# A change to a kernel

A Trainium2 kernel in raw Bass. Each change is traced through the code before it is run; then its result is given, and at the end why.

## The inputs

From the reference program:

~~~python
D_MODEL = 1024
BATCH = 1
SEQ = 256
DEPTH = 1
DEC_BATCH = 1
DEC_SEQ = 1024
PAST_LEN = 512
GRID_W = 64
HEAD_DIM = 64
N_Q_HEADS = 8
N_KV_HEADS = 2
Q_GROUP = N_Q_HEADS // N_KV_HEADS
ATTN_Q_W = N_Q_HEADS * HEAD_DIM
ATTN_KV_W = N_KV_HEADS * HEAD_DIM
Q_BLOCK = 128
ROPE_THETA = 10000.0
DN_HEADS = 8
DN_DK = 64
DN_DV = 64
DN_QK_W = DN_HEADS * DN_DK
DN_V_W = DN_HEADS * DN_DV
DN_CONV = 5
DN_CHUNK = 64
D_FF = -(-8 * D_MODEL // (3 * 256)) * 256
EPS = 1e-6
IN_WIDTHS = (ATTN_Q_W, ATTN_KV_W, ATTN_KV_W, DN_QK_W, DN_QK_W, DN_V_W, DN_V_W,
             2 * DN_HEADS, 2 * DN_HEADS, D_MODEL, D_MODEL)
IN_W = sum(IN_WIDTHS)
kernel_name = 'hybrid_gqa_gdn_prefix_diffusion_step'
_drawn_inputs = setup_inputs
def setup_inputs(seed: int = 0) -> dict:
    key = jax.random.key(seed)
    ks = jax.random.split(key, 32)
    nrm = lambda k, shape, s: jax.random.normal(k, shape, jnp.float32) * s
    dt = jax.random.uniform(ks[13], (DEPTH, 2, DN_HEADS), jnp.float32, 0.001, 0.1)
    return {
        'x_prompt': nrm(ks[0], (BATCH, SEQ, D_MODEL), 1.0),
        'x_sample': nrm(ks[1], (DEC_BATCH, DEC_SEQ, D_MODEL), 1.0),
        'cache_k': nrm(ks[2], (DEC_BATCH, DEPTH, PAST_LEN, N_KV_HEADS, HEAD_DIM), 1.0),
        'cache_v': nrm(ks[3], (DEC_BATCH, DEPTH, PAST_LEN, N_KV_HEADS, HEAD_DIM), 1.0),
        'state_fwd': nrm(ks[4], (DEC_BATCH, DEPTH, DN_HEADS, DN_DK, DN_DV), 0.1),
        'state_bwd': nrm(ks[5], (DEC_BATCH, DEPTH, DN_HEADS, DN_DK, DN_DV), 0.1),
        'c': nrm(ks[6], (DEC_BATCH, D_MODEL), 1.0),
        'c_ctx': nrm(ks[7], (D_MODEL,), 1.0),
        'w_ada': nrm(ks[8], (DEPTH, D_MODEL, 6 * D_MODEL), 0.5 * D_MODEL ** -0.5),
        'b_ada': nrm(ks[9], (DEPTH, 6 * D_MODEL), 0.02),
        'norm1_g': 1.0 + nrm(ks[10], (DEPTH, D_MODEL), 0.1),
        'w_in': nrm(ks[11], (DEPTH, D_MODEL, IN_W), D_MODEL ** -0.5),
        'q_norm_g': 1.0 + nrm(ks[12], (DEPTH, HEAD_DIM), 0.1),
        'k_norm_g': 1.0 + nrm(ks[14], (DEPTH, HEAD_DIM), 0.1),
        'conv_w': nrm(ks[15], (DEPTH, DN_CONV, 2 * DN_QK_W + DN_V_W), DN_CONV ** -0.5),
        'a_log': jnp.log(jax.random.uniform(ks[16], (DEPTH, 2, DN_HEADS), jnp.float32, 1.0, 16.0)),
        'dt_bias': jnp.log(jnp.expm1(dt)),
        'dn_norm_g': 1.0 + nrm(ks[17], (DEPTH, DN_DV), 0.1),
        'w_pa': nrm(ks[18], (DEPTH, ATTN_Q_W, D_MODEL), ATTN_Q_W ** -0.5),
        'w_pb': nrm(ks[19], (DEPTH, DN_V_W, D_MODEL), DN_V_W ** -0.5),
        'w_o': nrm(ks[20], (DEPTH, D_MODEL, D_MODEL), D_MODEL ** -0.5),
        'norm2_g': 1.0 + nrm(ks[21], (DEPTH, D_MODEL), 0.1),
        'w_gate': nrm(ks[22], (DEPTH, D_MODEL, D_FF), D_MODEL ** -0.5),
        'w_up': nrm(ks[23], (DEPTH, D_MODEL, D_FF), D_MODEL ** -0.5),
        'w_down': nrm(ks[24], (DEPTH, D_FF, D_MODEL), D_FF ** -0.5),
    }
def setup_inputs(seed=0):
    import zlib
    import numpy as np
    out = dict(_drawn_inputs(seed))
    spreads = {}
    factors = {'cache_k': 8.0,
     'cache_v': 8.0,
     'state_fwd': 8.0,
     'state_bwd': 28.817,
     'q_norm_g': 8.0,
     'dn_norm_g': 5.401}
    for name, (base, spread) in spreads.items():
        noise = np.random.default_rng([zlib.crc32(name.encode()), seed]).standard_normal(out[name].shape)
        drawn = base * np.exp(spread * noise) if base else spread * noise
        out[name] = jnp.asarray(drawn.astype(out[name].dtype))
    for name, factor in factors.items():
        out[name] = (out[name] * factor).astype(out[name].dtype)
    return out
~~~

## The kernel

This version passes the check below. Parts that the changes do not touch are left out, as marked.

~~~python
from contextlib import ExitStack
import numpy as np
import concourse.bass as bass
from concourse import mybir
F32 = mybir.dt.float32
F32R = mybir.dt.float32r
I32 = mybir.dt.int32
ACT = mybir.ActivationFunctionType
ALU = mybir.AluOpType
AX_X = mybir.AxisListType.X
P = 128
D = 1024
KT = D // P
CTX, LAT = 256, 1024
T = CTX + LAT
NT = T // P
GN = 320
# ... lines 18 to 22 left out
NH = 8
CONV = 5
EPS = 1e-6
CONV_TILES = 12
REST_TILES = 26
IN_TILES = CONV_TILES + REST_TILES
ADA1 = 2 * KT
ADA2 = 4 * KT
PADDED = T + 8
HT = T // 2
FILL0 = CONV_TILES + ADA2 // 2
FILL_TILES = IN_TILES - FILL0
def segments(lo, hi):
# ... lines 36 to 38 left out
    if hi > CTX:
        out.append((max(lo, CTX), hi, 1))
    return out
def ada_and_norm(nc, io, keep, h_hi, h_lo):
    with ExitStack() as ctx:
        sb = lambda n, s, d=F32: ctx.enter_context(nc.sbuf_tensor(n, s, d))
        sem = lambda n: ctx.enter_context(nc.semaphore(n))
        CH, SLOTS, XB_, HR = ADA1 // 4, 3, 5, 5
        x = sb("x_rows", [P, NT, D])
# ... lines 48 to 59 stand in the diff
        col_ps = ctx.enter_context(nc.psum_tensor("ada_col_ps", [P, 512], F32))
        x_ps = [ctx.enter_context(nc.psum_tensor(f"x_ps{i}", [P, 512], F32)) for i in range(XB_)]
# ... lines 62 to 64 left out
        ada_done, row_ready, cols_done, mod_ready, scale_ready = sem("ada_done"), sem("row_ready"), sem("cols_done"), sem("mod_ready"), sem("scale_ready")
# ... lines 66 to 69 left out
        bg_ps, bg_rows, bg_cols = sem("bg_ps"), sem("bg_rows_ready"), sem("bg_cols")
        mod, mod_s = keep["mod"], keep["mod_scale"]
        block = ctx.enter_context(nc.Block())
        TAPS = ((0, 3), (3, 5), (5, 8), (8, 10))
# ... lines 74 to 78 left out
        span = lambda b: (TAPS[b][0] * P, TAPS[b][1] * P)
# ... lines 80 to 87 left out
        def _(sp):
            for dst, src in ((c_raw, "c_t"), (b_ada, "b_ada"), (gains, "gains"), (keep["ident"], "ident")):
                sp.dma_start(dst[:], io[src]).then_inc(small_in, 16)
            for c in range(CH):
                if c >= SLOTS:
# ... lines 93 to 98 stand in the diff
            b, m = ORDER[n]
            eng.wait_ge(hi_ready, n + 1)
            lo0 = span(b)[0]
            e = nc.gpsimd if low_by(n) == "pool" else nc.vector
            for lo, hi, s in parts(b):
                last = e.tensor_tensor(h_lo[s][:, m, lo - HT * s:hi - HT * s], hf[:, n % HR, lo - lo0:hi - lo0], h_hi[s][:, m, lo - HT * s:hi - HT * s].bitcast(F32), ALU.subtract)
# ... lines 105 to 111 left out
        def _(act):
# ... lines 113 to 123 left out
            for c in range(CH):
                act.wait_ge(ada_done, c + 1)
                nc.scalar.activation(rows[:, 512 * c:512 * c + 512], ada_ps[c % 2][0:2, :], ACT.Copy).then_inc(row_ready, 1)
            act.wait_ge(bg_in, 16)
            nc.scalar.activation(bg_hi[:], bg_raw[:], ACT.Copy).then_inc(bg_split, 1)
            act.wait_ge(scale_ready, 1)
            def high(n):
                b, m = ORDER[n]
                if affine_by(n) == "act":
                    if n >= HR:
                        wait_low(act, n - HR)
                    act.wait_ge(xt_ready, n + 1)
                    t0, t1 = span(b)
# ... lines 137 to 147 left out
        def _(pe):
# ... lines 149 to 156 left out
            def turn(n):
                b, m = ORDER[n]
                pe.wait_ge(x_scaled, TAPS[b][1])
                if n >= XB_:
                    wait_affine(pe, n - XB_)
                for j in range(*TAPS[b]):
                    at = (j - TAPS[b][0]) * P
                    last = nc.tensor.transpose(x_ps[n % XB_][:, at:at + P], x[:, j, m * P:(m + 1) * P], keep["ident"][:])
                last.then_inc(xt_ready, 1)
            def beta_gate(n):
# ... lines 167 to 169 left out
                if m == 0 and b >= 2:
                    pe.wait_ge(bg_rows, b - 1)
# ... lines 172 to 182 left out
                last = nc.tensor.transpose(col_ps[:, 2 * t:2 * t + 2], rows[:, t * P:(t + 1) * P], keep["ident"][0:2, 0:2])
            last.then_inc(cols_done, 1)
# ... lines 185 to 188 left out
            for b in range(len(TAPS)):
                pe.wait_ge(bg_rows, b + 1)
# ... lines 191 to 197 stand in the diff
            dve.wait_ge(sumsq_done, NT)
            nc.vector.tensor_scalar(ss[:, 1], ss[:, 0], 1.0 / D, EPS, ALU.mult, ALU.add).then_inc(rms_step, 1)
# ... lines 200 to 205 left out
            nc.vector.tensor_tensor(bg_lo[:], bg_raw[:], bg_hi[:].bitcast(F32), ALU.subtract).then_inc(bg_split, 1)
            dve.wait_ge(cols_done, 1)
            nc.vector.tensor_tensor(mod[:, 0:ADA1], col_ps[:, 0:2 * ADA1].rearrange("p (t c) -> p t c", c=2), b_ada[:, 0:ADA1].unsqueeze(2).to_broadcast([P, ADA1, 2]), ALU.add).then_inc(mod_ready, 1)
            dve.wait_ge(mod_ready, 1)
            nc.vector.scalar_tensor_tensor(mod_s[:, 0], mod[:, 8:16], 1.0, gains[:, 0].unsqueeze(2).to_broadcast([P, KT, 2]), ALU.add, ALU.mult).then_inc(scale_ready, 1)
            dve.wait_ge(scale_ready, 1)
            def affine(n):
                b, m = ORDER[n]
                if n >= HR:
                    wait_low(dve, n - HR)
                dve.wait_ge(xt_ready, n + 1)
                t0, t1 = span(b)
                for lo, hi, seg in segments(t0, t1):
                    last = nc.vector.tensor_scalar(hf[:, n % HR, lo - t0:hi - t0], x_ps[n % XB_][:, lo - t0:hi - t0], mod_s[:, 0, m, seg:seg + 1], mod[:, m, seg:seg + 1], ALU.mult, ALU.add)
                last.then_inc(hf_of["dve"], 1)
# ... lines 221 to 227 stand in the diff
                if n >= 2 and low_by(n - 2) == "dve":
                    low(dve, n - 2)
                if n % KT == 5 and n > KT:
                    gate_rows(n // KT - 1)
            gate_rows(len(TAPS) - 1)
            dve.wait_ge(bg_cols, 1)
            nc.vector.tensor_copy(keep["bg"][:], col_ps[:, 0:NT * 32].rearrange("p (j n) -> p j n", n=32))
def split_product(nc, out, w_hi, w_lo, a_hi, a_lo, ks, first=True, last=True):
    for n, k in enumerate(ks):
        for q, (w, a) in enumerate(((w_hi, a_hi), (w_hi, a_lo), (w_lo, a_hi))):
            ins = nc.tensor.matmul(out, w(k), a(k), start=(first and n == 0 and q == 0), stop=(last and n == len(ks) - 1 and q == 2))
    return ins
def in_projection(nc, io, keep, tab, h_hi, h_lo):
    with ExitStack() as ctx:
# ... lines 242 to 250 stand in the diff
        conv_w = sb("conv_w_sb", [P, CONV_TILES, CONV])
        conv_now = sb("conv_w_now", [P, 2, CONV])
# ... lines 253 to 265 left out
        ps = [ctx.enter_context(nc.psum_tensor(f"proj_ps{i}", [P, 512], F32)) for i in range(8)]
        sq = lambda j: acc[:, j % 2, 0:1024]
        qn = lambda j: padded[:, j % 2, 0:512]
        row_ps, col_ps, ada_ps = ps[4:7], ps[6], ps[7]
# ... lines 270 to 273 left out
        w_in = keep["w_in_sems"]
        stored = [sem("stored0"), sem("stored1")]
        hi_ready, lo_ready, group_done = sem("w_hi_ready"), sem("w_lo_ready"), sem("group_done")
# ... lines 277 to 282 left out
        rows_done, squared, summed, rooted, inverse, rows_scaled, v_rows, cols_done, cols_out = (
            sem(n) for n in ("rows_done", "squared", "summed", "rooted", "inverse", "rows_scaled", "v_rows", "cols_done", "cols_out"))
# ... lines 285 to 291 left out
        LAST = FILL0 - 1
# ... lines 293 to 302 left out
        def _(sp):
# ... lines 304 to 307 left out
            sp.dma_start(wr[:], io["w_ada"][ADA1:ADA1 + 2].rearrange("u p k n -> p u k n")).then_inc(ada_in, 16)
            def conv(i, first):
                for p in range(2):
                    t = 2 * i + p
                    sp.wait_ge(lo_ready, t + 1)
                    sp.dma_start(raw[:, p], io["w_in"][bass.ds(t + 2, 1)].rearrange("o p k n -> p (o k) n")).then_inc(w_in[p], 16)
                    if first and p == 1:
                        for part, h in enumerate((h_hi, h_lo)):
                            sp.dma_start(io["h_late"][part], h[1][:].bitcast(F32)).then_inc(h_kept, 16)
# ... lines 317 to 319 left out
                    sp.dma_start(dst[:, CTX:T], stage[:, p, CTX + 4:T + 4]).then_inc(stored[p], 16)
            def load_tile(j):
                if j >= 2:
                    sp.wait_ge(rows_done, j - 1)
# ... lines 324 to 332 stand in the diff
                        sp.dma_start(io["g_rows"][d].rearrange("j h n -> (j h) n"), gr[:, d]).then_inc(g_out, 16)
                    for p in range(2):
# ... lines 335 to 338 left out
                if t < LAST:
                    sp.wait_ge(ada_lo, a + 1)
                    sp.dma_start(wr[:], io["w_ada"][ADA1 + 2 * a + 2:ADA1 + 2 * a + 4].rearrange("u p k n -> p u k n")).then_inc(ada_in, 16)
# ... lines 342 to 345 left out
                sp.dma_start(dst[:, CTX:T], stage[:, t % 2, CTX:T]).then_inc(stored[t % 2], 16)
            phases(sp, conv, rest)
            for p in range(2):
                sp.wait_ge(stored[p], 32 * (FILL0 // 2))
            sp.wait_ge(h_kept, 32)
            sp.wait_ge(g_out, 32)
        def evacuate(copy, g, t, p, conv, done):
            pieces = segments(g * GN, (g + 1) * GN) if conv else [(g * GN, (g + 1) * GN, 0)]
            src = ps[4 * p + g] if conv else ps[g]
            for lo, hi, _ in pieces:
                at = padded_column(lo) if conv else lo
# ... lines 357 to 359 left out
        def _(pool):
            for p in range(2):
                nc.gpsimd.memset(padded[:, p, 0:2], 0.0).then_inc(pads_zero, 1)
                nc.gpsimd.memset(padded[:, p, CTX + 2:CTX + 6], 0.0).then_inc(pads_zero, 1)
                nc.gpsimd.memset(padded[:, p, T + 6:T + 8], 0.0).then_inc(pads_zero, 1)
# ... lines 365 to 370 left out
        def _(act):
            cp = lambda o, s: nc.scalar.activation(o, s, ACT.Copy)
            def split_hi(t, p, arrivals, wait=True):
                act.wait_ge(w_in[p], 16 * arrivals)
                if wait:
                    act.wait_ge(group_done, 4 * t - 4)
                cp(whi[:, p], raw[:, p]).then_inc(hi_ready, 1)
# ... lines 378 to 413 left out
            def ada_out(a):
# ... lines 415 to 417 left out
                cp(mrow[:].rearrange("p u n -> p (u n)"), ada_ps[0:4, 256 * (a % 2):256 * (a % 2) + 256]).then_inc(ada_rows, 1)
# ... lines 419 to 428 left out
            def cols(j, n):
                act.wait_ge(cols_done, 2 * j + n + 1)
                cp(tile[:, j % 2, 1024 + 512 * n:1536 + 512 * n], col_ps[:]).then_inc(cols_out, 1)
# ... lines 432 to 435 left out
            def rest(t):
                a, j = t - CONV_TILES, delta_of(t)
# ... lines 438 to 445 stand in the diff
                for g in (0, 2):
# ... lines 447 to 461 left out
        def _(dve):
# ... lines 463 to 498 left out
            def split_lo(t, p, wait=True):
                dve.wait_ge(hi_ready, t + 1)
                if wait:
                    dve.wait_ge(group_done, 4 * t - 4)
                nc.vector.tensor_tensor(wlo[:, p], raw[:, p], whi[:, p].bitcast(F32), ALU.subtract).then_inc(lo_ready, 1)
# ... lines 504 to 536 left out
            def scaled(j):
# ... lines 538 to 541 left out
                if j >= 2:
                    dve.wait_ge(cols_done, 2 * j - 2)
                for k, dst in enumerate((qn(j), tile[:, p, 0:512])):
                    nc.vector.tensor_tensor(dst.rearrange("p (h d) -> p h d", d=HD), row_ps[k][:].rearrange("p (h d) -> p h d", d=HD),
# ... lines 546 to 553 stand in the diff
                for g in (1, 3):
                    dve.wait_ge(group_done, 4 * t + g + 1)
                    dve.wait_ge(stored[t % 2], 32 * (t // 2))
                    evacuate(nc.vector.tensor_copy, g, t, t % 2, False, dve_evac)
            split_lo(0, 0, False)
# ... lines 559 to 566 left out
            nc.vector.tensor_tensor(mod[:, ADA1:], mod_ps[:, :, 0:2], keep["b_ada"][:, ADA1:].unsqueeze(2).to_broadcast([P, ADA2, 2]), ALU.add).then_inc(mod_ready, 1)
            dve.wait_ge(mod_ready, 1)
            nc.vector.tensor_tensor(mod[:, ADA1:], mod_ps[:, :, 2:4], mod[:, ADA1:], ALU.add).then_inc(mod_ready, 1)
# ... lines 570 to 572 left out
        def _(pe):
# ... lines 574 to 583 left out
            def turn_rows():
                pe.wait_ge(v_step, 13)
                for d in range(2):
                    pe.wait_ge(cols_copied, d + 1)
                    nc.tensor.matmul(turn_ps[d], gc[:, d].rearrange("p j h -> p (j h)"), keep["ident"][:], start=True, stop=True).then_inc(rows_turned, 1)
                pe.wait_ge(rows_ready, 2)
            def conv(i, first):
                for p in range(2):
# ... lines 592 to 594 left out
                    pe.wait_ge(lo_ready, t + 1)
# ... lines 596 to 616 left out
                    ins = nc.tensor.transpose(mod_ps[:, 2 * a + u], mrow[:, u], keep["ident"][0:4, 0:4])
                ins.then_inc(ada_turned, 1)
            def rows(j):
# ... lines 620 to 627 left out
                    last = nc.tensor.transpose(row_ps[m // 4][:, (m % 4) * P:(m % 4 + 1) * P], cin[:, j % 2, m], keep["ident"][:])
# ... lines 629 to 636 left out
                    last = nc.tensor.transpose(col_ps[:, m * P:(m + 1) * P], src, keep["ident"][:])
# ... lines 638 to 662 left out
G_AT, NEGB_AT, BETA_AT, EG_AT, EGLG_AT, GATE_AT, EGL_AT = 0, 8, 16, 24, 32, 40, 48
def delta_scan(nc, io, keep, tab, h_hi, h_lo):
    with ExitStack() as ctx:
        sb = lambda n, s, d=F32: ctx.enter_context(nc.sbuf_tensor(n, s, d))
        sem = lambda n: ctx.enter_context(nc.semaphore("d_" + n))
# ... lines 668 to 674 left out
        XB = sb("x_base", [P, 2, NH, P], F32R)
        dg = sb("diag_blocks", [NH * 8, 256])
        xc = sb("diag_inverse", [NH * 8, 256])
        dt_, dsum = sb("diag_products", [NH * 8, 512]), sb("diag_sums", [NH * 8, 64])
        xo = sb("diag_inverse_pair", [NH * 8, 2, 256], F32R)
# ... lines 680 to 682 left out
        eyes = sb("eyes", [P, 2, P], F32R)
        S = sb("state", [P, 2, 2, 4, 2, HD])
# ... lines 685 to 693 stand in the diff
        SB_ = ctx.enter_context(nc.psum_tensor("bank_S", [P, 512], F32))
        FB = ctx.enter_context(nc.psum_tensor("bank_F", [P, 512], F32))
        names = ("eyes_ready zeroed state_in kept exp_ready relu_ready di_ready ds_ready nb_ready ni_ready xb_zero blocks_out blocks_in base_init base_step xo_ready pair_out xb_in "
                 "a_ps a_out z_ps x_ready xr_ps w_ready "
                 "ks_ps t1_ready r_ready kd_ready sd_ready wr_ps vn_ready qs_ps qs_ready av_ps o_ready st_ps s_ready "
                 "fill_hi fill_lo fill_ps fill_out h2_in masks_in").split()
        e = {n: sem(n) for n in names}
        keep["scan_sem"] = e[names[0]]
        grow_in = [[sem(f"grow_in{p}{c}") for c in range(2)] for p in range(2)]
# ... lines 703 to 709 stand in the diff
        K_AT = {(LV[1], 1): 0, (LV[2], 1): 1}
        REC_AT = {LV[0]: 0, LV[1]: 1, LV[2]: 2}
        UNITS = range(-3, NU + 1)
        has = lambda u: 0 <= u < NU
# ... lines 714 to 725 left out
        for u in UNITS:
# ... lines 727 to 736 left out
            for c in range(2):
                if has(u):
                    a_index["r", u, c] = len(a_index)
        SLOTS = 3 * len(LV) + 4
        BASE_ROWS = ((1, 2, 3, 4, 5), (6, 7), (8,), (9,))
        STEP_AT = {1: 0, 6: 9, 8: 13, 9: 15}
        BASE = 17
        HALF = [(m, hf) for hf in range(2) for m in range(FILL_TILES)]
# ... lines 745 to 766 stand in the diff
        @block.sync
        def _(sp):
            def load_kq(u):
                src = io["delta_t"][tile(u)][:, 1024:2048].rearrange("p (t n) -> p t n", t=2)
                sp.dma_start(kq[:, u % 4], src).then_inc(kq_in[u % 4], 16)
# ... lines 772 to 774 left out
            def load_rows(u):
                for c in range(2):
                    if has(u - 2):
                        sp.wait_ge(e["a_out"], a_index["k", u - 2, c, 1] + 1)
                    src = io["g_rows"][u % 2, tile(u), 4 * c:4 * c + 4].rearrange("h n -> (h n)").partition_broadcast(P)
                    sp.dma_start(DT[:, u % 2, c].rearrange("p h i -> p (h i)"), src).then_inc(grow_in[u % 2][c], 16)
            def blocks_out(k):
                sp.wait_ge(e["a_out"], a_index["k", k, 1, 1] + 1)
                for b in range(8):
                    rows = slice(16 * b, 16 * b + 16)
                    sp.dma_start(io["diag"][b].rearrange("h j i -> j h i"), NTf[rows, k % 4].rearrange("p c h i -> p (c h) i")[:, :, rows]).then_inc(e["blocks_out"], 16)
# ... lines 786 to 791 left out
            def inverse_in(k):
# ... lines 793 to 795 left out
                for b in range(8):
                    rows = slice(16 * b, 16 * b + 16)
                    for x in range(2):
                        sp.dma_start(XB[rows, x, :, rows].bitcast(F32), io["diag_inv"][b, :, x].rearrange("h i j -> i h j")).then_inc(e["xb_in"], 16)
# ... lines 800 to 811 stand in the diff
                        m, hf = HALF[t]
# ... lines 813 to 835 stand in the diff
                    load_kv(0)
                if has(u + 1) and u >= 0:
                    if has(u - 1):
# ... lines 839 to 841 left out
                for s in range(3, 6):
# ... lines 843 to 849 stand in the diff
                        for h in range(2):
# ... lines 851 to 853 left out
                if has(u + 3) and u >= 0:
                    if has(u - 1):
                        sp.wait_ge(e["qs_ps"], u)
# ... lines 857 to 868 stand in the diff
                sp.wait_ge(f_stored[i], 16 * (NF // 2))
        @block.gpsimd
        def _(pool):
            nc.gpsimd.sem_clear(range(keep["first_sem"].num + 1, keep["scan_sem"].num))
            for i in range(2):
                for d in range(2):
# ... lines 875 to 881 stand in the diff
            pool.wait_ge(e["zeroed"], 4)
            pool.wait_ge(e["masks_in"], 32)
            def decayed(u):
                pool.wait_ge(kv_in[u % 2], 16 * (u // 2 + 1))
                pool.wait_ge(e["s_ready"], u)
                nc.gpsimd.tensor_tensor(kd[:], kv[:, u % 2, 0].rearrange("p (h i) -> p h i", h=NH),
                                        col(u, EGLG_AT).unsqueeze(2).to_broadcast([P, NH, HD]), ALU.mult).then_inc(e["kd_ready"], 1)
# ... lines 889 to 891 left out
                nc.gpsimd.tensor_tensor(flat(Sd[:]), flat(S[:, lat(u), u % 2]), col(u, EGL_AT, 4).unsqueeze(2).to_broadcast([P, 4, 2 * HD]), ALU.mult).then_inc(e["sd_ready"], 1)
            def body(u):
                if has(u - 1):
                    decayed(u - 1)
                if has(u + 1):
                    k = u + 1
                    for c in range(2):
# ... lines 899 to 901 left out
                        nc.gpsimd.tensor_tensor(NI[:, k % 2, c], NTf[:, k % 4, c], idn(keep["ident"][:]), ALU.add).then_inc(e["ni_ready"], 1)
                if has(u + 3):
# ... lines 904 to 907 left out
                    for c in range(2):
                        pool.wait_ge(e["di_ready"], 2 * k + c + 1)
                        if has(u - 1):
# ... lines 911 to 913 left out
                        nc.gpsimd.tensor_tensor(NTf[:, k % 4, c], NTf[:, k % 4, c], col(k, NEGB_AT + 4 * c, 4).unsqueeze(2).to_broadcast([P, H4, P]), ALU.mult).then_inc(e["nb_ready"], 1)
            for u in UNITS:
                body(u)
# ... lines 917 to 923 stand in the diff
            def fill(u, s):
                for t in started(u, s):
                    if t + 1 < NF:
                        split_hi(t + 1)
                for t, g in ended(u, s):
                    act.wait_ge(e["fill_ps"], 2 * t + g + 1)
# ... lines 930 to 932 left out
            def decay(u, c):
                act.wait_ge(grow_in[u % 2][c], 16 * (u // 2 + 1))
                for m in range(H4):
                    at = G_AT + 4 * c + m
                    nc.scalar.activation(DT[:, u % 2, c, m], DT[:, u % 2, c, m], ACT.Relu, bias=tab[:, u % 2, tile(u), at:at + 1], scale=-1.0).then_inc(e["relu_ready"], 1)
# ... lines 938 to 947 left out
            def body(u):
                for i, lv in enumerate(LV):
                    fill(u, 3 * i)
                    for c in range(2):
                        if has(u):
# ... lines 953 to 955 left out
                    if has(u + 1) and lv == LV[1]:
                        inverse_pair(u + 1)
                    if has(u + 3) and lv in (LV[1], LV[2]):
# ... lines 959 to 973 stand in the diff
                    if t + 1 < NF:
                        split_lo(t + 1)
            def recur(u, c):
                wide = lambda at: col(u, at).unsqueeze(2).to_broadcast([P, NH, HD])
                if c == 0:
                    dve.wait_ge(kv_in[u % 2], 16 * (u // 2 + 1))
                    dve.wait_ge(e["ks_ps"], u + 1)
                    nc.vector.tensor_tensor(t1[:], heads, wide(EG_AT), ALU.mult).then_inc(e["t1_ready"], 1)
                    dve.wait_ge(e["t1_ready"], u + 1)
                    nc.vector.tensor_tensor(t1[:], kv[:, u % 2, 1].rearrange("p (h i) -> p h i", h=NH), t1[:], ALU.subtract).then_inc(e["r_ready"], 1)
# ... lines 984 to 986 left out
                elif c == 2:
                    dve.wait_ge(e["qs_ps"], u + 1)
                    nc.vector.tensor_tensor(t1[:], heads, wide(EG_AT), ALU.mult).then_inc(e["qs_ready"], 1)
                elif c == 3:
# ... lines 991 to 994 left out
                    nc.vector.tensor_tensor(ost[:, u % 2].rearrange("p (h i) -> p h i", h=NH), heads, t1[:], ALU.add).then_inc(e["o_ready"], 1)
# ... lines 996 to 1012 left out
            def diagonal(k, rows):
                d, x = dg[:], xc[:]
                si, sj = (1, 16) if k % 2 == 0 else (16, 1)
                at = [BASE * k + STEP_AT[rows[0]]]
# ... lines 1017 to 1037 left out
            def body(u):
# ... lines 1039 to 1054 left out
                for c in range(2):
                    if has(u):
                        a = a_index["r", u, c]
                        dve.wait_ge(e["a_ps"], a + 1)
                        nc.vector.tensor_tensor(Y[:, c], bank(a), idn(keep["ident"][:]), ALU.add).then_inc(e["a_out"], 1)
                    if has(u - 1) and c == 0:
                        recur(u - 1, 3)
                    fill(u, 3 * len(LV) + c)
                for c in range(2):
                    if has(u):
                        dve.wait_ge(e["xr_ps"], 2 * u + c + 1)
                        nc.vector.tensor_tensor(WT[:, c], bankB(c), XX[:, c, 1].bitcast(F32), ALU.add).then_inc(e["w_ready"], 1)
# ... lines 1067 to 1079 stand in the diff
            def a_bank_free(a):
                if a >= 2:
                    pe.wait_ge(e["a_out"], a - 1)
# ... lines 1083 to 1091 stand in the diff
                        k, part = divmod(i, 3)
                        w = flo if part == 2 else fhi
                        h = h_lo if part == 1 else h_hi
                        last = mm(FB[:, 0:GN], w[:, t % 2, k], h[:, k, g * GN:(g + 1) * GN], i == 0, i == 3 * KT - 1)
                    if hi == 3 * KT:
                        last.then_inc(e["fill_ps"], 1)
# ... lines 1098 to 1137 left out
            def body(u):
# ... lines 1139 to 1182 left out
                for c in range(2):
                    if has(u):
# ... lines 1185 to 1188 left out
                        last.then_inc(e["xr_ps"], 1)
                    if has(u - 1) and c == 0:
# ... lines 1191 to 1196 stand in the diff
def gate_and_keys(nc, io, keep, K2, Vs):
    with ExitStack() as ctx:
        sb = lambda n, s, d=F32: ctx.enter_context(nc.sbuf_tensor(n, s, d))
        sem = lambda n: ctx.enter_context(nc.semaphore(n))
        kvt = sb("kv_t", [P, 2, T])
# ... lines 1202 to 1216 left out
        of = sb("o_fwd", [P, NT, 512])
# ... lines 1218 to 1267 left out
                nc.tensor.transpose(k_ps[:, j * P:(j + 1) * P], kvt[:, 0, j * P:(j + 1) * P], keep["ident"][:])
            for j in range(NT):
                last = nc.tensor.transpose(v_ps[:, j * P:(j + 1) * P], kvt[:, 1, j * P:(j + 1) * P], keep["ident"][:])
# ... lines 1271 to 1278 left out
                        last = nc.tensor.transpose(t_ps[n % 2][:, (j - j0) * P:(j - j0 + 1) * P], k2[:, g, j], keep["ident"][:])
# ... lines 1280 to 1287 left out
                    last = nc.tensor.transpose(o_ps(j)[:, m * P:(m + 1) * P], of[:, j, m * P:(m + 1) * P], keep["ident"][:])
# ... lines 1289 to 1382 left out
def attend(nc, io, keep, K2, Vs):
    with ExitStack() as ctx:
        sb = lambda n, s, d=F32: ctx.enter_context(nc.sbuf_tensor("t_" + n, s, d))
        sem = lambda n: ctx.enter_context(nc.semaphore("t_" + n))
        LEAD, EARLY, LAG = 7, 4, 2
        SBANKS, SLOTS, HL, UR = 4, 12, 3, 8
# ... lines 1389 to 1391 left out
        base = [0]
# ... lines 1393 to 1482 left out
        def _(pe):
# ... lines 1484 to 1488 left out
            def rows(t):
# ... lines 1490 to 1492 left out
                    last = nc.tensor.transpose(m_ps[:, m * P:(m + 1) * P], qin[:, m], keep["ident"][:])
# ... lines 1494 to 1498 left out
                    last = nc.tensor.transpose(m_ps[:, m * P:(m + 1) * P], qd[:, 4 * c + m], keep["ident"][:])
# ... lines 1500 to 1521 left out
                        last = nc.tensor.transpose(t_ps[p % 2][:, (2 * n + a) * P:(2 * n + a + 1) * P], exps_slice(u, a, j), keep["ident"][:])
# ... lines 1523 to 1561 left out
        def _(act):
            cp = lambda o, s: nc.scalar.activation(o, s, ACT.Copy)
            nc.scalar.preload_act_table_set("natural_log_exp_and_others")
            def raw(t):
# ... lines 1566 to 1652 left out
                nc.gpsimd.tensor_tensor(D_[:, u % 2], keep["ident"][:].unsqueeze(1).to_broadcast([P, 2, P]), inv[:, u % 2].unsqueeze(2).to_broadcast([P, 2, P]), ALU.mult).then_inc(e["diag_ready"], 1)
# ... lines 1654 to 1698 left out
                nc.vector.tensor_tensor(pl[:, p % HL], t_ps[p % 2][:], ph[:, p % HL].bitcast(F32), ALU.subtract).then_inc(e["lo_ready"], 1)
# ... lines 1700 to 1751 left out
def mix_out(nc, io, keep, w, x1, h_hi, h_lo):
    with ExitStack() as ctx:
        tag = "m_"
        sb = lambda n, s, d=F32: ctx.enter_context(nc.sbuf_tensor(tag + n, s, d))
        sem = lambda n: ctx.enter_context(nc.semaphore(tag + n))
        raw, whi, wlo = w["raw"], w["hi"], w["lo"]
# ... lines 1758 to 1765 left out
        ps = [ctx.enter_context(nc.psum_tensor(f"{tag}ps{p}", [P, 4, 512], F32)) for p in range(2)]
        w_in = [sem(f"w_in{p}") for p in range(2)]
# ... lines 1768 to 1774 left out
        NU = 2 * N
# ... lines 1776 to 1836 left out
        def _(act):
            def split_hi(u):
                act.wait_ge(w_in[u % 2], 16 * (u // 2 + 1))
                if u >= 2:
                    act.wait_ge(e["done"], u - 1)
                cp(whi[:, u % 2], raw[:, u % 2]).then_inc(e["hi"], 1)
# ... lines 1843 to 1888 left out
        def _(dve):
            def split_lo(u):
                dve.wait_ge(e["hi"], u + 1)
                if u >= 2:
                    dve.wait_ge(e["done"], u - 1)
                nc.vector.tensor_tensor(wlo[:, u % 2], raw[:, u % 2], whi[:, u % 2].bitcast(F32), ALU.subtract).then_inc(e["lo"], 1)
# ... lines 1895 to 1989 left out
def feed_forward(nc, io, keep, w, x1, h_hi, h_lo):
    with ExitStack() as ctx:
        sb = lambda n, s, d=F32: ctx.enter_context(nc.sbuf_tensor("f_" + n, s, d))
        sem = lambda n: ctx.enter_context(nc.semaphore("f_" + n))
        raw, whi, wlo = w["raw"], w["hi"], w["lo"]
# ... lines 1995 to 1997 left out
        hf = sb("ff_f32", [P, 2, HT])
        xs, rstd = sg[:, 0], sg[:, 1]
        ps = [ctx.enter_context(nc.psum_tensor(f"f_ps{p}", [P, 4, 512], F32)) for p in range(2)]
# ... lines 2001 to 2008 left out
        NU = 2 * FT
# ... lines 2010 to 2083 left out
        def _(act):
            def split_hi(half, t, slot, arrivals, nk=KT, wait=True):
                act.wait_ge(W_IN[half][slot], 16 * arrivals)
                if wait:
                    act.wait_ge(E[half]["done"], t - 1)
                elif half:
                    act.wait_ge(E[0]["done"], NS - 1 + t)
                cp(whi[:, slot, 0:nk], raw[:, slot, 0:nk]).then_inc(E[half]["hi"], 1)
# ... lines 2092 to 2134 left out
        def _(dve):
            def split_lo(half, t, slot, nk=KT, wait=True):
                dve.wait_ge(E[half]["hi"], t + 1)
                if wait:
                    dve.wait_ge(E[half]["done"], t - 1)
                elif half:
                    dve.wait_ge(E[0]["done"], NS - 1 + t)
                nc.vector.tensor_tensor(wlo[:, slot, 0:nk], raw[:, slot, 0:nk], whi[:, slot, 0:nk].bitcast(F32), ALU.subtract).then_inc(E[half]["lo"], 1)
# ... lines 2143 to 2243 left out
def merge_and_ffn(nc, io, keep):
    with ExitStack() as ctx:
        sb = lambda n, s, d=F32: ctx.enter_context(nc.sbuf_tensor("mf_" + n, s, d))
        w = {"raw": sb("w_raw", [P, 2, KT, P]), "hi": sb("w_hi", [P, 2, KT, P], F32R), "lo": sb("w_lo", [P, 2, KT, P], F32R)}
        w["up_in"] = [ctx.enter_context(nc.semaphore(f"up_in{p}")) for p in range(2)]
        w["up_hi"], w["up_lo"] = (ctx.enter_context(nc.semaphore(n)) for n in ("up_hi", "up_lo"))
        x1 = sb("x1_second", [P, KT, HT])
        h_hi, h_lo = sb("h2_hi", [P, KT, HT], F32R), sb("h2_lo", [P, KT, HT], F32R)
        mix_out(nc, io, keep, w, x1, h_hi, h_lo)
        feed_forward(nc, io, keep, w, x1, h_hi, h_lo)
def build(nc, io):
    with ExitStack() as ctx:
        sb = lambda n, s, d=F32: ctx.enter_context(nc.sbuf_tensor(n, s, d))
        keep = {
            "ident": sb("ident_sb", [P, P]),
            "mod": sb("mod", [P, 48, 2]),
            "mod_scale": sb("mod_scale", [P, 2, KT, 2]),
# ... lines 2261 to 2278 stand in the diff
                in_projection(nc, io, keep, tab, h_hi, h_lo)
            with ExitStack() as c2:
                sb2 = lambda n, s, d=F32: c2.enter_context(nc.sbuf_tensor(n, s, d))
                keep["offdiag"] = sb2("offdiag_sb", [P, P])
                keep["levels"] = sb2("levels_sb", [P, LEVELS - 4, 2, P])
                delta_scan(nc, io, keep, tab, h_hi[0], h_lo[0])
# ... lines 2285 to 2326 left out
        "w_in": tiles_of(w[:, cols]),
# ... lines 2328 to 2348 left out
    io = {n: nc.dram_tensor(f"{n}_dram", a.shape, mybir.dt.from_np(a.dtype), kind="ExternalInput").ap() for n, a in data.items()}
    for n, shape in SCRATCH.items():
        io[n] = nc.dram_tensor(n, shape, F32, kind="Internal").ap()
    for n, shape in RESULTS.items():
        io[n] = nc.dram_tensor(f"{n}_out", shape, F32, kind="ExternalOutput").ap()
# ... lines 2354 to 2359 left out
~~~

## The check

Each version is built for the chip and then run in the instruction-level simulator with its race detector on. The run must end, and the outputs must be finite and agree with the reference within bounds. A version can fail by a data race, a semaphore race, a deadlock, NaN or inf, wrong values, a read of memory that it has not written, or a refusal by the build. The simulator fills memory that was never written with NaN and refuses most reads of bytes that still belong to an earlier tile.

## Change 1, to the kernel above

~~~diff
--- before.py
+++ after.py
@@ -48,12 +48,11 @@
         ss = sb("x_sumsq", [P, 3, NT])
         wa = sb("w_ada_slots", [P, SLOTS, 4, KT, P])
         c_raw = sb("c_raw", [P, KT, 2])
-        rows = sb("mod_rows", [2, ADA1 * P])
-        bg_raw = sb("bg_raw", [P, KT, 32])
-        bg_hi = sb("bg_hi", [P, KT, 32], F32R)
-        bg_lo = sb("bg_lo", [P, KT, 32], F32R)
-        bg_t = sb("bg_rows", [32, T])
+        rows = keep["w_raw"][0:2].rearrange("p t k n -> p (t k n)")
         hf = sb("h_f32", [P, HR, 3 * P])
+        bg_raw = hf[:, HR - 1, 0:KT * 32].rearrange("p (k n) -> p k n", k=KT)
+        bg_hi, bg_lo = (keep["w_lo"][:, p, 0:2].rearrange("p k n -> p (k n)").rearrange("p (k n) -> p k n", k=KT) for p in range(2))
+        bg_t = lambda b: x[0:32, TAPS[b][0], 0:span(b)[1] - span(b)[0]]
         sq = hf[:].rearrange("p r n -> p (r n)")[:, 0:D]
         c_act, b_ada, gains = keep["c_act"], keep["b_ada"], keep["gains"]
         ada_ps = [ctx.enter_context(nc.psum_tensor(f"ada_ps{i}", [P, 512], F32)) for i in range(2)]
@@ -93,6 +92,7 @@
                     sp.wait_ge(ada_done, c - SLOTS + 1)
                 sp.dma_start(wa[:, c % SLOTS], io["w_ada"][4 * c:4 * c + 4].rearrange("u p k n -> p u k n")).then_inc(ada_in[c % SLOTS], 16)
             sp.dma_start(bg_raw[:], io["w_bg"]).then_inc(bg_in, 16)
+            sp.wait_ge(cols_done, 1)
             for p in range(2):
                 sp.dma_start(keep["w_raw"][:, p], io["w_in"][p]).then_inc(keep["w_in_sems"][p], 16)
         def low(eng, n):
@@ -191,7 +191,7 @@
                 if b == 0:
                     pe.wait_ge(mod_ready, 1)
                 for j in range(*TAPS[b]):
-                    last = nc.tensor.transpose(col_ps[:, 32 * j:32 * j + 32], bg_t[:, j * P:(j + 1) * P], keep["ident"][0:32, 0:32])
+                    last = nc.tensor.transpose(col_ps[:, 32 * j:32 * j + 32], bg_t(b)[:, (j - TAPS[b][0]) * P:(j - TAPS[b][0] + 1) * P], keep["ident"][0:32, 0:32])
             last.then_inc(bg_cols, 1)
         @block.vector
         def _(dve):
@@ -221,7 +221,7 @@
             def gate_rows(b):
                 dve.wait_ge(bg_ps, b + 1)
                 t0, t1 = span(b)
-                nc.vector.tensor_copy(bg_t[:, t0:t1], ada_ps[b % 2][0:32, 0:t1 - t0]).then_inc(bg_rows, 1)
+                nc.vector.tensor_copy(bg_t(b), ada_ps[b % 2][0:32, 0:t1 - t0]).then_inc(bg_rows, 1)
             for n in range(N + 2):
                 if n < N and affine_by(n) == "dve":
                     affine(n)
@@ -242,9 +242,7 @@
         sb = lambda n, s, d=F32: ctx.enter_context(nc.sbuf_tensor(n, s, d))
         sem = lambda n: ctx.enter_context(nc.semaphore(n))
         ROWS, DR0 = NT * NH, CONV_TILES + 1
-        raw = keep["w_raw"]
-        whi = sb("w_hi", [P, 2, KT, P], F32R)
-        wlo = sb("w_lo", [P, 2, KT, P], F32R)
+        raw, whi, wlo = keep["w_raw"], keep["w_hi"], keep["w_lo"]
         padded = sb("conv_in", [P, 2, PADDED])
         acc = sb("conv_acc", [P, 2, PADDED - 4])
         stage = sb("proj_stage", [P, 2, PADDED - 4])
@@ -324,9 +322,8 @@
                 sp.dma_start(cin[:, j % 2], io["conv_t"][:, :, j * P:(j + 1) * P].rearrange("m p n -> p m n")).then_inc(tile_in[j % 2], 16)
             def rest(t):
                 a = t - CONV_TILES
-                if t + 2 < FILL0:
-                    sp.wait_ge(lo_ready, t + 1)
-                    sp.dma_start(raw[:, t % 2], io["w_in"][t + 2]).then_inc(w_in[t % 2], 16)
+                sp.wait_ge(lo_ready, t + 1)
+                sp.dma_start(raw[:, t % 2], io["w_in"][t + 2]).then_inc(w_in[t % 2], 16)
                 if t == CONV_TILES:
                     for d in range(2):
                         sp.wait_ge(rows_ready, d + 1)
@@ -438,8 +435,7 @@
                 if t > DR0 and delta_of(t - 1) is not None:
                     cols(j - 1 if j is not None else NT - 1, 1)
                     keep_tile(j - 1 if j is not None else NT - 1)
-                if t < LAST:
-                    split_hi(t + 1, (t + 1) % 2, (t + 1) // 2 + 1)
+                split_hi(t + 1, (t + 1) % 2, (t + 1) // 2 + 1)
                 if a:
                     ada_out(a - 1)
                 ada_split(a)
@@ -546,8 +542,7 @@
                                             dss[:, p, 2, 8 * k:8 * k + 8].unsqueeze(2).to_broadcast([P, 8, HD]), ALU.mult).then_inc(rows_scaled, 1)
             def rest(t):
                 j = delta_of(t)
-                if t < LAST:
-                    split_lo(t + 1, (t + 1) % 2)
+                split_lo(t + 1, (t + 1) % 2)
                 if j is not None:
                     sums(j)
                     scaled(j)
@@ -685,9 +680,7 @@
         Sd = sb("state_decayed", [P, 4, 2, HD])
         vn, kd, t1 = (sb(n, [P, NH, HD]) for n in ("v_new", "k_decayed", "scan_tmp"))
         ost = sb("o_stage", [P, 2, 512])
-        fraw = sb("fill_raw", [P, 2, KT, P])
-        fhi = sb("fill_hi", [P, 2, KT, P], F32R)
-        flo = sb("fill_lo", [P, 2, KT, P], F32R)
+        fraw, fhi, flo = keep["w_raw"], keep["w_hi"], keep["w_lo"]
         fout = sb("fill_stage", [P, 2, 2, GN])
         A = [ctx.enter_context(nc.psum_tensor(f"bank_A{e}", [P, 512], F32)) for e in range(2)]
         BC = [ctx.enter_context(nc.psum_tensor(f"banks_bc{e}", [P, 2, 512], F32)) for e in range(2)]
@@ -703,7 +696,7 @@
         kq_in = [sem(f"kq_in{i}") for i in range(4)]
         kv_in = [sem(f"kv_in{i}") for i in range(2)]
         o_stored = [sem(f"o_stored{i}") for i in range(2)]
-        fw_in = [sem(f"fill_in{i}") for i in range(2)]
+        fw_in = keep["w_in_sems"]
         f_stored = [sem(f"fill_stored{i}") for i in range(2)]
         block = ctx.enter_context(nc.Block())
         LV = list(range(4, LEVELS))
@@ -745,22 +738,19 @@
         NF, PER = len(HALF), 6 * KT
         pieces = {}
         at = [0]
-        def plan(u, s, quota):
-            got = []
-            t, i = divmod(at[0], PER)
-            n = min(quota, 3 * KT - i % (3 * KT))
-            if t < NF and n:
-                got.append((t, i // (3 * KT), i % (3 * KT), i % (3 * KT) + n))
-                at[0] += n
-            pieces[u, s] = got
+        RELOAD = 5
+        def quota(u):
+            if u < 0:
+                return 12 if u == -1 else 6
+            return 3 if u < RELOAD or u >= RELOAD + 2 else 0
         for u in UNITS:
             for s in range(SLOTS):
-                plan(u, s, 4 if -1 <= u < NT - 1 or u >= NT else 0)
-                if u < NT and at[0] > PER * FILL_TILES:
-                    over = at[0] - PER * FILL_TILES
-                    t, g, lo, hi = pieces[u, s][0]
-                    pieces[u, s] = []
-                    at[0] -= hi - lo
+                t, i = divmod(at[0], PER)
+                n = min(quota(u), 3 * KT - i % (3 * KT))
+                pieces[u, s] = []
+                if n and t < (FILL_TILES if u < RELOAD else NF):
+                    pieces[u, s] = [(t, i // (3 * KT), i % (3 * KT), i % (3 * KT) + n)]
+                    at[0] += n
         assert at[0] == PER * NF
         started = lambda u, s: [t for t, g, lo, hi in pieces[u, s] if g == 0 and lo == 0]
         ended = lambda u, s: [(t, g) for t, g, lo, hi in pieces[u, s] if hi == 3 * KT]
@@ -800,12 +790,20 @@
             def store(u):
                 sp.wait_ge(e["o_ready"], u + 1)
                 sp.dma_start(io["o_rows"][u % 2, tile(u)], ost[:, u % 2]).then_inc(o_stored[u % 2], 16)
+            def reload(u, i):
+                if u in (RELOAD, RELOAD + 1):
+                    n = 4 * (u - RELOAD) + i
+                    ks = slice(2 * (n // 2), 2 * (n // 2) + 2)
+                    if n == 0:
+                        sp.wait_ge(e["fill_ps"], 2 * FILL_TILES)
+                    sp.dma_start((h_hi, h_lo)[n % 2][:, ks].bitcast(F32), io["h_late"][n % 2][:, ks]).then_inc(e["h2_in"], 16)
             def load_weights(t):
                 sp.dma_start(fraw[:, t % 2], io["w_in"][FILL0 + HALF[t][0]]).then_inc(fw_in[t % 2], 16)
             def fill(u, s):
                 for t in started(u, s):
                     if t + 2 < NF:
-                        sp.wait_ge(e["fill_lo"], t + 1)
+                        if t:
+                            sp.wait_ge(e["fill_lo"], t)
                         load_weights(t + 2)
                 for t, g in ended(u, s):
                     if g == 1:
@@ -813,23 +811,21 @@
                         sp.wait_ge(e["fill_out"], 2 * t + 2)
                         dst = io["proj_t"][FILL0 - CONV_TILES + m][:, 640 * hf:640 * hf + 640]
                         sp.dma_start(dst, fout[:, t % 2].rearrange("p g n -> p (g n)")).then_inc(f_stored[t % 2], 16)
-                        if t == FILL_TILES - 1:
-                            sp.dma_start(h_hi[:].bitcast(F32), io["h_late"][0]).then_inc(e["h2_in"], 16)
-                            sp.dma_start(h_lo[:].bitcast(F32), io["h_late"][1]).then_inc(e["h2_in"], 16)
+            load_rows(0)
+            load_kq(0)
             for name in ("offdiag", "levels"):
                 sp.dma_start(keep[name][:], io[name]).then_inc(e["masks_in"], 16)
-            load_weights(0)
-            load_weights(1)
+            load_rows(1)
+            load_kq(1)
+            load_kq(2)
             sp.wait_ge(e["zeroed"], 4)
             for d in range(2):
                 for h in range(2):
                     sp.dma_start(S[half(h), 1, d, :, h], io["state_in"][d, half(h)]).then_inc(e["state_in"], 16)
-            sp.wait_ge(e["xb_zero"], 1)
             for u in UNITS:
-                if has(u + 3):
-                    if u < 0:
-                        load_kq(u + 3)
+                if has(u + 3) and u >= -1:
                     load_rows(u + 3)
+                reload(u, 0)
                 for s in range(0, 3):
                     fill(u, s)
                 if u == -1:
@@ -843,7 +839,10 @@
                     fill(u, s)
                 if has(u + 1):
                     inverse_out(u + 1)
+                    if u == -1:
+                        sp.wait_ge(e["xb_zero"], 1)
                     inverse_in(u + 1)
+                reload(u, 1)
                 if u == 4:
                     sp.wait_ge(e["s_ready"], 4)
                     for d in range(2):
@@ -857,12 +856,14 @@
                     load_kq(u + 3)
                 if has(u + 2):
                     blocks_out(u + 2)
+                reload(u, 2)
                 if has(u - 1):
                     store(u - 1)
                 for s in range(9, SLOTS):
                     fill(u, s)
                 if has(u + 2):
                     blocks_in(u + 2)
+                reload(u, 3)
             sp.wait_ge(e["kept"], 64)
             for i in range(2):
                 sp.wait_ge(o_stored[i], 16 * NT)
@@ -875,7 +876,6 @@
                     nc.gpsimd.memset(S[:, i, d], 0.0).then_inc(e["zeroed"], 1)
             nc.gpsimd.tensor_copy(eyes[:, 0], keep["ident"][:]).then_inc(e["eyes_ready"], 1)
             nc.gpsimd.tensor_scalar(eyes[:, 1], keep["ident"][:], -1.0, None, ALU.mult).then_inc(e["eyes_ready"], 1)
-            nc.gpsimd.tensor_scalar(XB[:].rearrange("p t h i -> p (t h) i"), keep["ident"][:].unsqueeze(1).to_broadcast([P, 2 * NH, P]), 0.0, None, ALU.mult).then_inc(e["xb_zero"], 1)
             nc.gpsimd.memset(xc[:], 0.0).then_inc(e["base_init"], 1)
             pool.wait_ge(e["base_init"], 1)
             nc.gpsimd.memset(xc[:, 0:256:17], 1.0).then_inc(e["base_init"], 1)
@@ -917,7 +917,7 @@
         @block.scalar
         def _(act):
             def split_hi(t):
-                act.wait_ge(fw_in[t % 2], 16 * (t // 2 + 1))
+                act.wait_ge(fw_in[t % 2], 16 * (FILL0 // 2 + t // 2 + 1))
                 if t >= 2:
                     act.wait_ge(e["fill_ps"], 2 * t - 2)
                 nc.scalar.activation(fhi[:, t % 2], fraw[:, t % 2], ACT.Copy).then_inc(e["fill_hi"], 1)
@@ -959,15 +959,12 @@
                         decay(u + 3, lv - LV[1])
                 for s in range(3 * len(LV), SLOTS):
                     fill(u, s)
-            split_hi(0)
             for u in UNITS:
                 body(u)
         @block.vector
         def _(dve):
-            dve.wait_ge(e["zeroed"], 4)
-            dve.wait_ge(e["masks_in"], 32)
             def split_lo(t):
-                dve.wait_ge(e["fill_hi"], t + 1)
+                dve.wait_ge(e["fill_hi"], t)
                 nc.vector.tensor_tensor(flo[:, t % 2], fraw[:, t % 2], fhi[:, t % 2].bitcast(F32), ALU.subtract).then_inc(e["fill_lo"], 1)
             def fill(u, s):
                 for t in started(u, s):
@@ -1067,13 +1064,14 @@
                     if has(u - 1) and c == 0:
                         recur(u - 1, 4)
                     fill(u, 3 * len(LV) + 2 + c)
-            split_lo(0)
+            nc.vector.tensor_scalar(XB[:].rearrange("p t h i -> p (t h) i"), keep["ident"][:].unsqueeze(1).to_broadcast([P, 2 * NH, P]), 0.0, None, ALU.mult).then_inc(e["xb_zero"], 1)
             for u in UNITS:
+                if u == -2:
+                    dve.wait_ge(e["zeroed"], 4)
+                    dve.wait_ge(e["masks_in"], 32)
                 body(u)
         @block.tensor
         def _(pe):
-            pe.wait_ge(e["eyes_ready"], 2)
-            pe.wait_ge(e["zeroed"], 4)
             mm = lambda o, a, b, st=True, sp_=True: nc.tensor.matmul(o, a, b, start=st, stop=sp_)
             kT = lambda u, m: kq[:, u % 4, 1, m * P:(m + 1) * P]
             qT = lambda u, m: kq[:, u % 4, 0, m * P:(m + 1) * P]
@@ -1083,9 +1081,10 @@
             def fill(u, s):
                 for t, g, lo, hi in pieces[u, s]:
                     if g == 0 and lo == 0:
-                        pe.wait_ge(e["fill_lo"], t + 1)
+                        if t:
+                            pe.wait_ge(e["fill_lo"], t)
                         if t == FILL_TILES:
-                            pe.wait_ge(e["h2_in"], 32)
+                            pe.wait_ge(e["h2_in"], 128)
                     if lo == 0 and 2 * t + g:
                         pe.wait_ge(e["fill_out"], 2 * t + g)
                     for i in range(lo, hi):
@@ -1191,6 +1190,9 @@
                         recur(u - 1, 4)
                     fill(u, 3 * len(LV) + 2 + c)
             for u in UNITS:
+                if u == 0:
+                    pe.wait_ge(e["eyes_ready"], 2)
+                    pe.wait_ge(e["zeroed"], 4)
                 body(u)
 KEYS = CTX + PAST + LAT
 KTILES = KEYS // P
@@ -2261,18 +2263,20 @@
             "bg": sb("beta_gate_cols", [P, NT, 32]),
             "ones": sb("ones_sb", [P, P]),
         }
+        keep["w_in_sems"] = [ctx.enter_context(nc.semaphore(f"w_in{p}")) for p in range(2)]
         keep["first_sem"] = ctx.enter_context(nc.semaphore("first_sem"))
         with ExitStack() as c0:
             keep["tri"] = c0.enter_context(nc.sbuf_tensor("tri_sb", [P, 2, P], F32))
             tab = c0.enter_context(nc.sbuf_tensor("scalar_table", [P, 2, NT, SCW], F32))
             h_hi = [c0.enter_context(nc.sbuf_tensor("h_hi0", [P, KT, HT], F32R))]
             h_lo = [c0.enter_context(nc.sbuf_tensor("h_lo0", [P, KT, HT], F32R))]
+            keep["w_raw"] = c0.enter_context(nc.sbuf_tensor("w_raw", [P, 2, KT, P], F32))
+            keep["w_hi"] = c0.enter_context(nc.sbuf_tensor("w_hi", [P, 2, KT, P], F32R))
+            keep["w_lo"] = c0.enter_context(nc.sbuf_tensor("w_lo", [P, 2, KT, P], F32R))
             with ExitStack() as c1:
                 h_hi.append(c1.enter_context(nc.sbuf_tensor("h_hi1", [P, KT, HT], F32R)))
                 h_lo.append(c1.enter_context(nc.sbuf_tensor("h_lo1", [P, KT, HT], F32R)))
                 keep["c_act"] = c1.enter_context(nc.sbuf_tensor("c_silu", [P, KT, 2], F32))
-                keep["w_raw"] = c1.enter_context(nc.sbuf_tensor("w_raw", [P, 2, KT, P], F32))
-                keep["w_in_sems"] = [c1.enter_context(nc.semaphore(f"w_in{p}")) for p in range(2)]
                 keep["b_ada"] = c1.enter_context(nc.sbuf_tensor("b_ada_sb", [P, 48], F32))
                 keep["gains"] = c1.enter_context(nc.sbuf_tensor("norm_gains", [P, 2, KT], F32))
                 ada_and_norm(nc, io, keep, h_hi, h_lo)
~~~

### Trace

1. The hunks in order.
- Ada setup: `rows` moves onto `w_raw`, `bg_raw` onto `hf` slot 4, `bg_hi`/`bg_lo` onto `w_lo`, `bg_t` onto `x`.
- SP gains `sp.wait_ge(cols_done, 1)` before the `w_in` loads.
- Beta/gate transposes and copies use `bg_t(b)`.
- In-projection: kept `raw, whi, wlo`; the guards at the last `rest` trips go, on SP, ACT and DVE.
- Scan: shared weight buffers, `fw_in = keep["w_in_sems"]`, a new `quota`, `RELOAD`, `reload`, shifted `fill_lo`/`fill_hi` counts.
- Scan startup: load order, `XB` zeroing moved from Pool to DVE, start waits moved.
- Build: `w_in_sems` before `first_sem`; three weight buffers in `c0`.

2. Space. During ada, `w_hi` and `w_lo` add 2·8192 = 16384 bytes per partition. `rows` gives back 8192, three `bg` tensors 3072, and `bg_t` 1280·4 = 5120, 16384 in all. The later two stages hold the same 24 KiB of weights as before. Nothing grows.

3. `rows` on `w_raw`. Shape 2·8·128 = 2048 = ADA1·P. ACT writes four chunks and PE transposes sixteen slices, the last incrementing `cols_done`. Can a weight DMA land on unread rows? SP waits for `cols_done`, and the Trainium skill's TensorE page states that matmuls complete in program order, transposes being matmuls. The `w_bg` load stands before that wait, so the wait blocks nothing that `cols_done` needs among the printed lines. Closed.

4. `bg_raw` in `hf`. Slot 4 starts at element 1536 and takes 256; `sq` takes 0 to 1023, so they are disjoint. The first affine into slot 4 is n = 4. If on ACT, it follows `scale_ready`, from a DVE instruction after the `bg_lo` subtraction, and DVE is a FIFO with a chain of waits there. If on DVE, ACT's read of `bg_raw` must be over; the subtraction consumes `bg_hi`, whose production is that read, and its wait lies in lines 200 to 205, left out. `bg_hi` and `bg_lo` take `w_lo[:, 0]` and `w_lo[:, 1]`, 256 elements each; the next writer of `w_lo` is the in-projection block.

5. `bg_t(b)` in `x`. The batches own tiles 0, 3, 5, 8 as their first tile; widths are 384, 256, 384, 256, inside 1024. Could the copy overwrite untransposed x? `gate_rows(0)` runs at n = 13, `(1)` at 21, `(2)` at 29, `(3)` after the loop, each after `bg_ps` b+1. That product needs all eight m of the batch, each preceded by its `turn`. The final transpose subtracts `TAPS[b][0]`, so j = 4 reads columns 128 to 255 of tile 3's row. Indices agree.

6. Last in-projection trips. FILL0 = 28. At t = 26 SP waits `lo_ready` 27 and loads tile 28 into slot 0; at t = 27 it waits 28 and loads tile 29 into slot 1. ACT at 27 does `split_hi(28, 0, 15)`: 240 on `w_in[0]` is 15 arrivals, tiles 0, 2 … 28. `group_done` 108 means tile 26 finished, so slot 0 of `whi` is free. DVE needs `hi_ready` 29, which ACT gives. None of these waits uses tile 27's own completion, so no cycle.

7. Handover to the scan. Is any count off by one? t = 0 is already split. `split_hi(1)` waits 16·15 on slot 1: tile 29 is the fifteenth odd tile. t = 2 waits 256, the sixteenth; t = 19 waits 384, the twenty-fourth. `split_hi(1)` gives `fill_hi` 1 and `split_lo(1)` waits 1; PE at t waits `fill_lo` t; SP waits the same before reusing raw slot t%2. For t = 0 the split ended in the former block; likewise the `keep["bg"]` copy ended in the ada block, that one without an increment. `split_hi(t)` at t ≥ 2 waits `fill_ps` 2t−2, which ends t−2.

8. Does `sem_clear(range(first_sem + 1, scan_sem))` erase `w_in_sems` with tile 29 in flight? They are now entered before `first_sem`, outside the range if numbers ascend as that range itself assumes.

9. The plan, with LV of three levels: SLOTS = 13. Units −3 and −2 give 78 each (156), −1 gives 156 (312, with 12 left to a multiple of 24 at its start). Then 3 per slot: 168 remain, 56 slots, ending at u = 4, slot 3, at 480. Units 5 and 6 give none. From u = 7, 480/3 = 160 slots end at u = 19, slot 3. `at[0]` = 960 = 48·20, so the assertion holds, and no piece crosses a 24 boundary.

10. Slot progress on SP. Starts: t = 0, 1 in u = −3 (slots 0, 8); 2, 3 in −2 (3, 11); 4, 5, 6 in −1 (3, 7, 11). At u = −1, slot 3, SP waits `fill_lo` 4, made at t = 3's start in u = −2. At slot 7 it waits 5, made at slot 3. Load 6 is issued at slot 3, before `inverse_out(0)`, so ACT's `split_hi(6)` at slot 7 is fed. No cycle appears.

11. Reload. n = 0 waits `fill_ps` 20, all ten first-half tiles, so PE no longer reads `h_hi`/`h_lo`. n = 0…7 covers k pairs 0…3 for both parts; 8·16 = 128 matches PE's wait at t = 10, first reached in u = 7. SP issues the last one at u = 6's end, after stores and blocks that depend on unit 6 or earlier. Closed.

12. Start waits. `XB` is zeroed by DVE from finite `ident`, legal SBUF operands; SP waits `xb_zero` at u = −1 before the first `inverse_in`. Masks are issued before the loop, so DVE's wait at −2 is met. `S` is first used by PE for recurrences, u ≥ 1. Whether PE reads `eyes` or DVE reads masks earlier lies in omitted bodies; Pool keeps its own `masks_in` wait. `load_rows(0..2)` and `load_kq(0..2)` are each issued once.

13. Weighing. The riskiest new access is the weight DMA over `rows` in `w_raw`, closed by `sp.wait_ge(cols_done, 1)`; next are the shared `fill_lo` counts, which balance. What remains is the omitted early use of `eyes` or masks, which would be a race. The forecast is a pass.

Verdict before the run: it passes the check (chance of passing: 77 in 100).

### Result

The version passed the check. It also gave the right result on a Trainium2 chip.

## Why change 1 passed

A near version was refused by the build:

~~~text
AssertionError: ran out of SBUF while allocating tensor bg_rows (dt.float32[32, 1280]); need 5120B, have 4640B (base=224704, top=229344)
  line 2358, in kernel: build(nc, io)
  line 2282, in build: ada_and_norm(nc, io, keep, h_hi, h_lo)
  line 55, in ada_and_norm: bg_t = sb("bg_rows", [32, T])
  line 44, in <lambda>: sb = lambda n, s, d=F32: ctx.enter_context(nc.sbuf_tensor(n, s, d))
~~~

From that version to this one:

~~~diff
--- before.py
+++ after.py
@@ -49,10 +49,9 @@
         wa = sb("w_ada_slots", [P, SLOTS, 4, KT, P])
         c_raw = sb("c_raw", [P, KT, 2])
-        rows = keep["w_lo"][0:2].bitcast(F32).rearrange("p t k n -> p (t k n)")
-        bg_raw = sb("bg_raw", [P, KT, 32])
-        bg_hi = sb("bg_hi", [P, KT, 32], F32R)
-        bg_lo = sb("bg_lo", [P, KT, 32], F32R)
-        bg_t = sb("bg_rows", [32, T])
-        hf = keep["w_hi"][:].bitcast(F32).rearrange("p t k n -> p (t k n)")[:, 0:HR * 3 * P].rearrange("p (r n) -> p r n", r=HR)
+        rows = keep["w_raw"][0:2].rearrange("p t k n -> p (t k n)")
+        hf = sb("h_f32", [P, HR, 3 * P])
+        bg_raw = hf[:, HR - 1, 0:KT * 32].rearrange("p (k n) -> p k n", k=KT)
+        bg_hi, bg_lo = (keep["w_lo"][:, p, 0:2].rearrange("p k n -> p (k n)").rearrange("p (k n) -> p k n", k=KT) for p in range(2))
+        bg_t = lambda b: x[0:32, TAPS[b][0], 0:span(b)[1] - span(b)[0]]
         sq = hf[:].rearrange("p r n -> p (r n)")[:, 0:D]
         c_act, b_ada, gains = keep["c_act"], keep["b_ada"], keep["gains"]
@@ -94,4 +93,5 @@
                 sp.dma_start(wa[:, c % SLOTS], io["w_ada"][4 * c:4 * c + 4].rearrange("u p k n -> p u k n")).then_inc(ada_in[c % SLOTS], 16)
             sp.dma_start(bg_raw[:], io["w_bg"]).then_inc(bg_in, 16)
+            sp.wait_ge(cols_done, 1)
             for p in range(2):
                 sp.dma_start(keep["w_raw"][:, p], io["w_in"][p]).then_inc(keep["w_in_sems"][p], 16)
@@ -192,5 +192,5 @@
                     pe.wait_ge(mod_ready, 1)
                 for j in range(*TAPS[b]):
-                    last = nc.tensor.transpose(col_ps[:, 32 * j:32 * j + 32], bg_t[:, j * P:(j + 1) * P], keep["ident"][0:32, 0:32])
+                    last = nc.tensor.transpose(col_ps[:, 32 * j:32 * j + 32], bg_t(b)[:, (j - TAPS[b][0]) * P:(j - TAPS[b][0] + 1) * P], keep["ident"][0:32, 0:32])
             last.then_inc(bg_cols, 1)
         @block.vector
@@ -222,5 +222,5 @@
                 dve.wait_ge(bg_ps, b + 1)
                 t0, t1 = span(b)
-                nc.vector.tensor_copy(bg_t[:, t0:t1], ada_ps[b % 2][0:32, 0:t1 - t0]).then_inc(bg_rows, 1)
+                nc.vector.tensor_copy(bg_t(b), ada_ps[b % 2][0:32, 0:t1 - t0]).then_inc(bg_rows, 1)
             for n in range(N + 2):
                 if n < N and affine_by(n) == "dve":
~~~

Space in `ada_and_norm` is the tight point. `keep["w_hi"]` and `keep["w_lo"]` now live through that stage, adding 16384 bytes per partition. The change returns exactly as much: `rows` 8192, `bg_raw`, `bg_hi` and `bg_lo` 3072, `bg_t` 5120.

The near version kept `bg_t = sb("bg_rows", [32, T])` and three 1024-byte tensors, with `hf` laid over `w_hi`. Its message says that 5120 bytes were needed and 4640 left, 480 short. A [32, 1280] tensor costs its full row length in the free dimension, so having few partitions saves nothing. The passing version drops 3072 + 5120 = 8192 bytes and gives `hf` its own 7680, a net 512. From the message, 224704 − 3072 + 7680 = 229312, which is 32 bytes under 229344.

The rule is the allocator's limit, from the message. The line that removes the refused tensor is `bg_t = lambda b: x[0:32, TAPS[b][0], 0:span(b)[1] - span(b)[0]]`.

Putting `bg_hi` and `bg_lo` in `w_lo` displaces `rows` to `w_raw`, where the `w_in` loads would land on it. The added `sp.wait_ge(cols_done, 1)` orders them. A version without that wait: not run.

The trace in hindsight. Step 2 decided it: 16384 added against 16384 returned matches the code, and the near version's 480-byte shortfall shows that this sum mattered; step 2 did not work out that only 32 bytes remain. Step 3 closes the ordering that the move of `rows` creates.

Steps 4, 5 and 12 rest partly on left-out lines: the `bg_split` wait, the beta/gate product, and early uses of `eyes`, `S` and the masks. Step 8 assumes ascending semaphore numbers, and step 9 infers three levels. The pass settles the step 12 doubt for the simulator's race detector; on the chip the right result came from a run, which does not prove every ordering.

To carry over. When buffers are made to live through an earlier stage, add up that stage's SBUF bytes per partition, counting a 32-partition tensor at its full row length. For each tensor then laid over another, find the wait that holds back the next writer of those bytes.
